# A change to a kernel

A Trainium2 kernel in raw Bass. Each change is traced through the code before it is run; then its result is given, and at the end why.

## The inputs

From the reference program:

~~~python
D_MODEL = 2048
BATCH = 1
SEQ = 256
DEPTH = 1
MIX_WIDTH = D_MODEL
GDN_WIDTH = MIX_WIDTH // 2
GDN_HEAD_DIM = 128
GDN_HEADS = GDN_WIDTH // GDN_HEAD_DIM
GDN_CHUNK = 64
CONV_WIDTH = 4
RG_WIDTH = MIX_WIDTH - GDN_WIDTH
RG_BLOCKS = 8
RG_BLOCK_DIM = RG_WIDTH // RG_BLOCKS
LRU_C = 8.0
N_GROUPS = 4
EXPERTS_PER_GROUP = 8
N_EXPERTS = N_GROUPS * EXPERTS_PER_GROUP
TOP_K = 2
EXPERT_FF = D_MODEL // 4
NORM_EPS = 1e-6
IN_COLS = 4 * GDN_WIDTH + 2 * GDN_HEADS + 2 * RG_WIDTH
kernel_name = "hymba_gdn_rglru_hmoe_block"
~~~

The reference program's inputs, by name, type and shape:

~~~text
x: float32 [1, 256, 2048]
norm_mix_w: float32 [1, 2048]
w_in: float32 [1, 2048, 6160]
gdn_conv_w: float32 [1, 4, 3072]
gdn_a_log: float32 [1, 8]
gdn_dt_bias: float32 [1, 8]
gdn_norm_w: float32 [1, 128]
rg_conv_w: float32 [1, 4, 1024]
rg_conv_b: float32 [1, 1024]
rg_w_rgate: float32 [1, 8, 128, 128]
rg_b_rgate: float32 [1, 1024]
rg_w_igate: float32 [1, 8, 128, 128]
rg_b_igate: float32 [1, 1024]
rg_lambda: float32 [1, 1024]
rg_norm_w: float32 [1, 1024]
w_out: float32 [1, 2048, 2048]
norm_ffn_w: float32 [1, 2048]
router_w_group: float32 [1, 2048, 4]
router_b_group: float32 [1, 4]
router_w_expert: float32 [1, 2048, 32]
router_b_expert: float32 [1, 32]
expert_w1: float32 [1, 32, 2048, 512]
expert_w3: float32 [1, 32, 2048, 512]
expert_w2: float32 [1, 32, 512, 2048]
norm_final_w: float32 [2048]
~~~

## The kernel

This version passes the check below. Parts that the changes do not touch are left out, as marked.

~~~python
from contextlib import ExitStack
import numpy as np
import concourse.bass as bass
from concourse import mybir
F32 = mybir.dt.float32
F32R = mybir.dt.float32r
I32 = mybir.dt.int32
BF16 = mybir.dt.bfloat16
U32 = mybir.dt.uint32
ALU = mybir.AluOpType
ACT = mybir.ActivationFunctionType
AX = mybir.AxisListType
P = 128
D = 2048
T = 256
NT = T // P
KD = D // P
NH = 8
# ... lines 19 to 27 left out
PIECE = 2048
RING = 3
# ... lines 30 to 32 left out
EPS = 1e-6
# ... lines 34 to 36 left out
HD2 = D // 2
# ... lines 38 to 42 left out
C_ID = 0
# ... lines 44 to 50 left out
C_END = C_SEL + 16
# ... lines 52 to 78 left out
        self.eng, self.sem, self.base, self.n = eng, sem, 0, 0
# ... lines 80 to 98 left out
def build(nc, ins, out, slots=SLOTS):
    (x, norm_mix_w, w_in, gdn_conv_w, gdn_a_log, gdn_dt_bias, gdn_norm_w, rg_conv_w, rg_conv_b, rg_w_rgate,
     rg_b_rgate, rg_w_igate, rg_b_igate, rg_lambda, rg_norm_w, w_out, norm_ffn_w, router_w_group,
     router_b_group, router_w_expert, router_b_expert, expert_w1, expert_w3, expert_w2, norm_final_w, const) = ins
    with ExitStack() as ctx:
        def sb(name, shape, dt=F32):
            return ctx.enter_context(nc.sbuf_tensor(name, shape, dt))
        def sem(name):
            return ctx.enter_context(nc.semaphore(name))
        bank = [ctx.enter_context(nc.psum_tensor(f"bank{i}", [P, 512], F32)) for i in range(8)]
        with ExitStack() as rounded:
# ... lines 110 to 112 left out
            wparts = sbr("w_parts", [P, RING, 2, PIECE])
# ... lines 114 to 124 left out
        cst = sb("cst", [P, C_END])
# ... lines 126 to 130 left out
            def take(self, *dims):
                n = int(np.prod(dims))
                a = self.ap[:, self.at:self.at + n]
                self.at += n
                assert self.at <= self.size, (self.at, self.size)
                if len(dims) == 1:
                    return a
                names = "abcd"[:len(dims)]
                return a.rearrange(f"p ({' '.join(names)}) -> p {' '.join(names)}", **dict(zip(names, dims)))
        raw = fw[:, 0:RING * PIECE].rearrange("p (s n) -> p s n", s=RING)
# ... lines 141 to 186 left out
        eps_c = sb("eps_c", [P, 2])
# ... lines 188 to 191 left out
        xn = mixT[:, :, :].rearrange("p (t k) i -> p t (k i)", t=NT)
        R0 = Region(fw[:, RING * PIECE:], 6144)
        junk = R0.take(D)
        wba = R0.take(KD, 16)
        vec = R0.take(2, P)
# ... lines 197 to 203 stand in the diff
        gk = R0.take(NT, NH)
        bt = R0.take(NT, NH)
        alog = R0.take(NH)
        ealog = R0.take(NH)
        dtb = R0.take(NH)
        junkd = hT[:, 0:4, :].rearrange("p a b -> p (a b)")
        below = cst[:, C_TRI:C_TRI + P]
        sel = cst[0:32, C_SEL:C_SEL + 16]
        x2 = fw[:, 8192:12288].rearrange("p (t d) -> p t d", t=NT)
        hn_hi = [fw_r[:, D:2 * D], fw_r[:, 2 * D:3 * D]]
        hn_lo = [misc_r[:, 0:D], fw_r[:, 0:D]]
        px = fw_r[:, 6144:8192].rearrange("p (q k t) -> p q k t", q=2, k=4)
        wfin = fw[:, 0:D]
        ahead = [fw[:, 6144:8192], spare[:, :]]
        rw = cst[:, C_BIG:C_BIG + KD * 36].rearrange("p (k n) -> p k n", k=KD)
        rb = cst[:, C_BIG + KD * 36:C_BIG + KD * 36 + 36]
        R4 = Region(misc[:, D:], 640)
# ... lines 221 to 253 left out
        junk2 = fw[:, D:2 * D]
        junk3 = cst[:, C_BIG + KD * 36 + 36:C_BIG + KD * 36 + 548]
        ident = cst[:, C_ID:C_ID + P]
        ones = cst[:, C_ONE:C_ONE + P]
        FIRST = (0, 1, 4, 5, 6, 0, 1, 4)
        s_cst = sem("s_cst")
# ... lines 260 to 265 stand in the diff
        s_tok = sem("s_tok")
        s_bu = sem("s_bu")
        s_gk = sem("s_gk")
        s_vec = sem("s_vec")
        s_wba = sem("s_wba")
        s_win = [sem(f"s_win{b}") for b in range(RING)]
        s_high = sem("s_high")
        s_restD = sem("s_restD")
        s_hH = sem("s_hH")
        s_hL = sem("s_hL")
# ... lines 276 to 284 left out
        s_xss = sem("s_xss")
        s_xh = sem("s_xh")
        s_xT = sem("s_xT")
        s_ba = sem("s_ba")
# ... lines 289 to 291 left out
        s_alog = sem("s_alog")
# ... lines 293 to 401 left out
        w_in_v = w_in[0].rearrange("(k p) n -> p k n", p=P)
        BLOCK_COL = [0, GW, 2 * GW, 3 * GW, 4 * GW + 2 * NH, 5 * GW + 2 * NH]
        x_v = x[0].rearrange("(t p) d -> p t d", p=P)
        w_out_v = w_out[0].rearrange("(k p) n -> p k n", p=P)
        out_v = out[0].rearrange("(t p) d -> p t d", p=P)
# ... lines 407 to 415 stand in the diff
                sp.dma_start(raw[:, b % RING].rearrange("p (k n) -> p k n", k=KD),
                             w_in_v[:, :, bass.ds(h * P + BLOCK_COL[b], P)]).then_inc(s_win[b % RING], 16)
            def load_rg(h):
                sp.dma_start(rgw[:, 0, :], rg_w_rgate[0, h]).then_inc(s_rgw, 16)
                sp.dma_start(rgw[:, 1, :], rg_w_igate[0, h]).then_inc(s_rgw, 16)
            for b in range(6):
                if b >= RING:
                    slot_free(b)
                load_block(0, b)
# ... lines 425 to 431 stand in the diff
            sp.wait_ge(s_barow, 1)
# ... lines 433 to 440 stand in the diff
                        sp.wait_ge(s_D, h)
# ... lines 442 to 447 stand in the diff
                             w_out_v[:, c * 4:c * 4 + 4, n * 512:(n + 1) * 512]).then_inc(s_win[m % RING], 16)
                if m == RING - 1:
                    sp.wait_ge(s_prm, 1)
                    sp.dma_start(x2, x_v).then_inc(s_x2r, 16)
                    sp.dma_start(ffnp[:, :], norm_ffn_w[0].rearrange("(p k) -> p k", k=KD)).then_inc(s_ffnp, 16)
                if m == 10:
# ... lines 454 to 457 left out
                    sp.dma_start(rb[:, 0:NG], router_b_group.broadcast_to([P, NG])).then_inc(s_rw, 16)
                    sp.dma_start(rb[:, NG:], router_b_expert.broadcast_to([P, NE])).then_inc(s_rw, 16)
# ... lines 460 to 471 left out
            sp.dma_start(ahead[0], expert_piece(AHEAD, 0)[:, 0:D]).then_inc(s_ahead, 16)
            sp.wait_ge(s_mix, 2 * NH)
            sp.dma_start(ahead[1], expert_piece(AHEAD, 0)[:, D:D + 1024]).then_inc(s_ahead, 16)
# ... lines 475 to 479 left out
            with sp.Fori(0, rounds) as r:
                with sp.Fori(1, AHEAD) as e:
# ... lines 482 to 489 left out
                with sp.Fori(AHEAD + 1, NE - 1) as e:
# ... lines 491 to 496 left out
                for c, landed in ((slice(0, D), s_ew[2:4]), (slice(D, 2 * D), s_ewl)):
# ... lines 498 to 509 left out
            sp.dma_start(wfin, norm_final_w.rearrange("(a d) -> a d", a=1).broadcast_to([P, D])).then_inc(s_wfin, 16)
            for i in range(2 * NT):
                c = slice(i % 2 * 1024, i % 2 * 1024 + 1024)
# ... lines 513 to 516 left out
        def _(pe):
            def mm(o, l, r, start, stop):
                return nc.tensor.matmul(o, l, r, start=start, stop=stop, skip_group_check=True)
            def tr(o, i, n=P):
                return nc.tensor.transpose(o, i, ident[0:n, 0:n])
            pe.wait_ge(s_id, 16)
# ... lines 523 to 542 stand in the diff
                    mm(bank[2][0:32, 0:T], wbp[:, k].rearrange("p q n -> p (q n)"), parts[:, 0, k, :], k == 0, k == KD - 1)
                    l = mm(bank[2][0:16, 0:T], wbp[:, k, 0, :], parts[:, 1, k, :], False, k == KD - 1)
                return l
            def token_major():
                pe.wait_ge(s_cst, 16)
# ... lines 548 to 551 left out
            def running_sums():
# ... lines 553 to 555 left out
                mm(bank[6][:, 0:16], ident, g, False, True)
                mm(bank[6][:, 16:24], ones, gk[:, 0, :], True, True)
                for t in range(NT):
                    o = bank[6][0:NH, T + t * P:T + (t + 1) * P]
                    mm(o, gk[:, t, :], below, True, False)
                    l = mm(o, gk[:, t, :], ident, False, True)
                l.then_inc(s_tokT, 1)
            def wait_piece(g):
                pe.wait_ge(s_restD, g + 1)
            def project(h):
                for b in range(6):
# ... lines 567 to 570 left out
                    w = wparts[:, b % RING].rearrange("p a (k n) -> p a k n", k=KD)
                    for k in range(KD):
                        if isinstance(h, int) and h == 0 and b == 0 and k % 2 == 0:
                            pe.wait_ge(s_hL, k // 2 + 1)
# ... lines 575 to 590 left out
            def values(h):
                pe.wait_ge(s_aq, h + 1)
                pe.wait_ge(s_silu, h * 3 + 3)
                for t in range(NT):
                    l = tr(bank[5][:, t * P:(t + 1) * P], cq[:, 2, t * P:(t + 1) * P])
# ... lines 596 to 602 left out
            def norms(h):
                pe.wait_ge(s_on, h + 1)
                for t in range(NT):
                    l = tr(bank[7][:, T + t * P:T + (t + 1) * P], on[:, t, :])
# ... lines 607 to 610 left out
            def heads(h, fill, last_done, nxt):
# ... lines 612 to 648 left out
                mm(bank[7][:, P:T], A[:, 0, 1, :], yv[:, 0, :], False, False)
                fill(4)
                pe.wait_ge(s_r1, h + 1)
                mm(bank[5][:, 2 * P:3 * P], tt[:, 1, 1, :], yv[:, 1, :], True, True).then_inc(s_y1m, 1)
                fill(4)
# ... lines 654 to 668 stand in the diff
            for _ in steps:
                pass
            keys(0)
            gates(0)
            def body(i, first):
                steps = project(i)
                def fill(n):
                    for _ in range(n):
                        next(steps, None)
                heads(i - 1, fill, not first, i)
                keys(i)
                for _ in steps:
# ... lines 681 to 683 left out
            with pe.Fori(2, NH) as i:
                body(i, False)
            def wo(m, o, first, last, chunks=range(4)):
                n, c = WOUT[m]
                wait_piece(NH * 6 + m)
                w = wparts[:, m % RING].rearrange("p a (k n) -> p a k n", k=4)
                for k in chunks:
                    for t in range(NT):
# ... lines 692 to 700 left out
                        elif k == 3 and last and m < 8:
# ... lines 702 to 709 left out
            steps = early()
            share = iter((2, 3, 3, 4, 4, 2, 3, 2, 3, 3, 3, 2, 3, 3, 3, 3, 2))
            def fill_w(n):
                for _ in range(next(share)):
                    next(steps)
            heads(NH - 1, fill_w, True, None)
            square_sums(NH - 1)
            for _ in steps:
# ... lines 718 to 722 left out
            def transposes(n):
                pe.wait_ge(s_x2, n + 1)
                for k in range(4):
                    for t in range(NT):
                        l = tr(bank[2 * n + k // 2][:, (k % 2 * NT + t) * P:(k % 2 * NT + t + 1) * P],
# ... lines 728 to 752 left out
            def wo_last(t):
                for m in (14, 15):
                    c = WOUT[m][1]
                    wait_piece(NH * 6 + m)
                    w = wparts[:, m % RING].rearrange("p a (k n) -> p a k n", k=4)
                    for k in range(4):
# ... lines 759 to 764 left out
                        elif m == 15 and k == 3:
                            l.then_inc(s_wl, 1)
                        yield
            def transposes_last(t):
                pe.wait_ge(s_x3, t + 1)
                for k in range(4):
                    l = tr(bank[6 + t][:, k * P:(k + 1) * P], x2[:, t, (12 + k) * P:(13 + k) * P])
# ... lines 772 to 847 left out
            def combine(n, pair, t):
# ... lines 849 to 853 left out
                for i in range(t * 4, t * 4 + 4):
# ... lines 855 to 859 left out
                    c = slice(col % 2 * 512, col % 2 * 512 + 512)
                    mm(o, w, y_hi[:, col // 2, c], True, False)
                    mm(o, w, y_lo[col // 2][:, c], False, True).then_inc(s_comb, 1)
            def places(n, first):
# ... lines 864 to 866 left out
                for pair in range(2):
                    for v in range(2):
                        for t in range(NT):
                            l = tr(bank[6 + pair][:, (v * NT + t) * P:(v * NT + t + 1) * P],
# ... lines 871 to 877 left out
            def quad(n, q, first, last, ends=None, has_ahead=False):
                for j in range(QUAD):
# ... lines 880 to 902 left out
                    elif j == 2:
                        combine(n, 0, 0)
                    elif j == 3 and not last:
                        gates_next(pe.snap(n + 1))
                    pe.wait_ge(s_hs, e + 1)
                    for k in range(FC):
                        l = tr(bank[3][:, k * P:(k + 1) * P], hs.rearrange("p (f k) -> p k f", k=FC)[:, k])
# ... lines 910 to 924 left out
                    for which in range(2):
                        pe.wait_ge(s_ew[4 + which], e * 16 + 16)
                        w2 = ewp[4 + which].rearrange("p (k n) -> p k n", n=D)
                        for i in range(2):
                            for k in range(2 * which, 2 * which + 2):
                                for side in range(2):
                                    col = (side ^ (j % 2)) * HD2 + i * 512
# ... lines 932 to 936 left out
            with pe.Fori(0, rounds) as r:
                gather_first(pe.snap(r * NQUAD), r)
                quad(pe.snap(r * NQUAD), 0, True, False)
                with pe.Fori(1, AHEAD // QUAD) as q:
                    quad(pe.snap(r * NQUAD + q), q, False, False)
                quad(pe.snap(r * NQUAD + AHEAD // QUAD), AHEAD // QUAD, False, False, has_ahead=True)
                with pe.Fori(AHEAD // QUAD + 1, NQUAD - 1) as q:
# ... lines 944 to 948 left out
        def _(act):
# ... lines 950 to 957 left out
                  (vec[72:88, 1, :], norm_mix_w[0].rearrange("(h p) -> h p", p=P)),
                  (vec[88:89, 1, :], gdn_norm_w),
                  (vec[89:105, 1, :], norm_ffn_w[0].rearrange("(h p) -> h p", p=P))]
            for to, of in rv:
                act.dma_start(to, of).then_inc(s_vec, 16)
# ... lines 963 to 976 stand in the diff
                    act.wait_ge(s_proj, g - RING + 1)
# ... lines 978 to 983 stand in the diff
                for k in range(2):
# ... lines 985 to 994 stand in the diff
            act.activation(ealog, alog, ACT.Exp)
            def beta_decay():
                act.wait_ge(s_ba, 1)
                act.activation(bas[0:32, :], bank[2][0:32, 0:T], ACT.Copy).then_inc(s_bas, 1)
            def beta_decay_exp():
                act.wait_ge(s_bu, 1)
                act.activation(bt, bank[6][:, 32:64].rearrange("p (t n) -> p t n", t=NT)[:, :, 0:NH], ACT.Tanh, scale=0.5)
                act.activation(eu, uu, ACT.Exp, scale=-1.0).then_inc(s_bath, 1)
            def decay_rows():
                act.wait_ge(s_tokT, 1)
                act.activation(rows[:, 0:NT], bank[6][0:NH, T:].rearrange("p (t i) -> p t i", t=NT), ACT.Copy)
                act.activation(rows[:, NT], bank[6][0:NH, T + P:], ACT.Copy).then_inc(s_barow, 1)
            def evac(h, b):
                act.wait_ge(s_proj, h * 6 + b + 1)
                src = bank[b % 2][:, 0:T]
                if b == 3:
                    act.activation(thz, src, ACT.Tanh, scale=0.5)
                act.activation((th[:, 0], th[:, 1], th[:, 2], zr, xr, gg)[b], src, ACT.Copy).then_inc(s_evac, 1)
            def tanh_half(h, b):
                act.wait_ge(s_conv, h * 3 + b + 1)
                act.activation(th[:, b], cq[:, b], ACT.Tanh, scale=0.5).then_inc(s_th, 1)
            def squares(h):
                act.wait_ge(s_silu, h * 3 + 2)
                act.activation(sq, cq[:, 0, :], ACT.Square).then_inc(s_sq2, 1)
            def decays(h):
                act.wait_ge(s_gbm, h + 1)
                for q, bias in ((0, Q_NG), (1, Q_OFF), (2, Q_NG + 1)):
                    l = act.activation(Dk[:, q], gb[:, q], ACT.Exp, bias=pc[:, bias:bias + 1])
                l.then_inc(s_D, 1)
            def out_squares(h):
                act.wait_ge(s_o, h + 1)
                for t in range(NT):
                    l = act.activation(junk1, bank[7][:, t * P:(t + 1) * P], ACT.Square, accum_out=oss[:, t:t + 1])
                    link(l)
            def roots(h):
                act.wait_ge(s_w, h + 1)
                for t in range(NT):
                    l = act.activation(fr[:, t:t + 1], oss[:, t:t + 1], ACT.Sqrt, scale=1.0 / HD, bias=cqc[:, t:t + 1])
                l.then_inc(s_rt, 1)
                act.wait_ge(s_ssy, h + 1)
                act.activation(sqy, bank[6][:, 0:T], ACT.Sqrt, bias=eps_c[:, 0:1]).then_inc(s_yrt, 1)
            def scaled(h):
                act.wait_ge(s_f, h + 1)
                for t in range(NT):
                    l = act.activation(on[:, t, :], bank[7][:, t * P:(t + 1) * P], ACT.Copy, scale=fi[:, t:t + 1])
                l.then_inc(s_on, 1)
            def values(h):
                act.wait_ge(s_vT, h + 1)
                act.wait_ge(s_sdk, h + 1)
                for t in range(NT):
                    l = act.activation(vt[:, t, :], bank[5][:, t * P:(t + 1) * P], ACT.Copy, scale=sdk[:, t:t + 1])
                l.then_inc(s_vt, 1)
            def gates(h):
                act.wait_ge(s_rgmm, h + 1)
                act.wait_ge(s_ph, h + 1)
                act.activation(lru[:, 0], bank[6][:, 0:T], ACT.Tanh, scale=0.5, bias=ph_bias(0)).then_inc(s_ri, 1)
                act.activation(lru[:, 1], bank[6][:, T:], ACT.Tanh, scale=0.5, bias=ph_bias(1)).then_inc(s_ri, 1)
            def gelu_square(h):
                act.wait_ge(s_evac, h * 6 + 6)
                act.activation(gl2, gg, ACT.Square, scale=GELU_C ** 0.5).then_inc(s_gsq, 1)
            def factors(h):
                act.wait_ge(s_la, h + 1)
                act.activation(lru[:, 3], lru[:, 2], ACT.Exp)
                act.activation(lru[:, 4], lru[:, 2], ACT.Exp, scale=2.0)
                act.activation(lru[:, 5], lru[:, 2], ACT.Tanh).then_inc(s_a, 1)
                act.wait_ge(s_gv, h + 1)
                act.activation(gl2, gl2, ACT.Tanh, scale=GELU_S).then_inc(s_gth, 1)
            def key_norms(h):
                act.wait_ge(s_k1, h + 1)
                act.activation(sdk[:, :], k1[:, :], ACT.Sqrt).then_inc(s_sdk, 1)
                act.wait_ge(s_m2, h + 1)
                act.activation(lru[:, 4], lru[:, 5], ACT.Sqrt, scale=-1.0).then_inc(s_mu, 1)
            def y_square(h):
                act.wait_ge(s_y, h + 1)
                act.activation(sqy, yb, ACT.Square, scale=0.5 * QSCALE).then_inc(s_sqy, 1)
            def heads(h, between):
                between(0)
                for lv in range(1, LEVELS):
                    act.wait_ge(s_P, h * (LEVELS - 1) + lv)
                    act.activation(pm, bank[3][:, T:].rearrange("p (t i) -> p t i", t=NT), ACT.Copy).then_inc(s_Pc, 1)
                    between(lv)
                act.wait_ge(s_y0m, h + 1)
                act.activation(yv[:, 0, :], bank[5][:, 0:P], ACT.Copy).then_inc(s_y0, 1)
                between(LEVELS)
                act.wait_ge(s_y1m, h + 1)
                act.activation(yv[:, 2, :], bank[5][:, 2 * P:3 * P], ACT.Copy).then_inc(s_y1, 1)
# ... lines 1081 to 1084 left out
            beta_decay()
            high(3, 0, 2)
# ... lines 1087 to 1089 left out
            high(4, 1, 2)
# ... lines 1091 to 1093 left out
            high(5, 2, 2)
# ... lines 1095 to 1154 left out
            act.activation(px[:, 0], mixT[:, 0:4, :], ACT.Copy).then_inc(s_mixH, 1)
# ... lines 1156 to 1158 left out
            def mix_high():
                act.wait_ge(s_proj, NH * 6)
                for lo, hi in ((8, 12),):
                    act.activation(parts[:, 0, lo:hi, :], mixT[:, lo:hi, :], ACT.Copy).then_inc(s_mixH, 1)
            def mix_high_late():
                act.wait_ge(s_mix, 2 * NH - 2)
                for lo, hi in ((4, 7), (12, 15)):
                    act.activation(parts[:, 0, lo:hi, :], mixT[:, lo:hi, :], ACT.Copy).then_inc(s_mixH, 1)
# ... lines 1167 to 1199 left out
            def high_rows(t, lo, hi):
                act.activation(hn_hi[t].rearrange("q (k p) -> q k p", k=KD)[:, :, lo:hi],
                               x2[:, t].rearrange("q (p k) -> q k p", k=KD)[:, :, lo:hi], ACT.Copy).then_inc(s_hnH, 1)
            act.wait_ge(s_tri, 1)
            def row_squares(n, t):
                act.activation(junk3, x2[:, t, n * 512:(n + 1) * 512], ACT.Square,
                               accum_out=sums[:, t, n:n + 1]).then_inc(s_sums, 1)
                act.wait_ge(s_sums, n * NT + t + 1)
            for n in range(3):
# ... lines 1209 to 1213 left out
                if n == 2:
                    act.wait_ge(s_restD, NH * 6 + 14)
                    high_rows(0, 0, 96)
                act.wait_ge(s_h2mm, n + 1)
                for i in range(2):
                    l = act.activation(hT[:, 4 * n + 2 * i:4 * n + 2 * i + 2, :],
                                       bank[2 * n + i][:, :].rearrange("p (k i) -> p k i", k=2), ACT.Copy)
                l.then_inc(s_h2T, 1)
            act.wait_ge(s_restD, NH * 6 + 15)
            high_rows(1, 0, 96)
            for t in range(NT):
# ... lines 1225 to 1227 left out
                act.activation(hT[:, 12:16, t * P:(t + 1) * P], bank[6 + t][:, :].rearrange("p (k i) -> p k i", k=4),
                               ACT.Copy).then_inc(s_h2T, 1)
                act.wait_ge(s_sumd, t + 1)
                act.activation(stat[:, 2 + t:3 + t], stat[:, t:t + 1], ACT.Sqrt, scale=1.0 / D, bias=eps_c[:, 0:1])\
# ... lines 1232 to 1234 left out
            for t in range(NT):
                act.activation(le[:, t, 0:NG], lg[:, t, 0:NG], ACT.Exp, bias=gts[:, t, 0:1],
                               accum_out=gts[:, t, 1:2])
# ... lines 1238 to 1242 left out
            def gate_slots(n):
                act.wait_ge(s_gsm, n + 1)
                for side in range(2):
                    rows = slice(side * 64, side * 64 + SLOTS)
                    l = act.activation(gs[rows, :].rearrange("p (a b) -> p a b", b=2),
                                       bank[7][rows, 0:8].rearrange("p (a b) -> p a b", b=4)[:, :, 2 * side:2 * side + 2],
                                       ACT.Copy)
                l.then_inc(s_gs, 1)
            def gathered(n, banks):
                for g in (1, 3, 5, 7):
                    act.wait_ge(s_xg, n * 8 + g + 1)
                    for c in range(2):
                        l = act.activation(xT[:, 2 * g + c, :], bank[banks[g]][:, c * T:(c + 1) * T], ACT.Copy,
                                           scale=ffnp[:, 2 * g + c:2 * g + c + 1])
                    l.then_inc(s_xeA, 1)
            def quad(n, last):
                for j in range(QUAD):
# ... lines 1260 to 1263 left out
                    act.activation(hs, bank[2][:, :], ACT.Copy, scale=gs[:, j:j + 1]).then_inc(s_hs, 1)
                    act.wait_ge(s_HT, e + 1)
                    act.activation(eth, bank[3][:, :].rearrange("p (k i) -> p k i", k=FC)[:, :, 0:SLOTS],
                                   ACT.Tanh, scale=0.5).then_inc(s_eth, 1)
                    if j == 1:
                        act.wait_ge(s_placeT_mm, n + 1)
                        for pair in range(2):
                            l = act.activation(placeT[:, pair].rearrange("p v t -> p (v t)"), bank[6 + pair][:, :],
                                               ACT.Copy)
# ... lines 1273 to 1277 left out
                    for i in range(2):
# ... lines 1279 to 1282 left out
                        for side in range(2):
                            act.activation(y_hi[side * 64:side * 64 + 64, side ^ (j % 2), i * 512:(i + 1) * 512],
                                           bank[4 + i][side * 64:side * 64 + 64, :], ACT.Copy).then_inc(s_yeA, 1)
            with act.Fori(0, rounds) as r:
                gathered(act.snap(r * NQUAD), FIRST)
                gate_slots(act.snap(r * NQUAD))
                with act.Fori(0, NQUAD - 1) as q:
                    quad(act.snap(r * NQUAD + q), False)
                quad(act.snap(r * NQUAD + (NQUAD - 1)), True)
            act.activation(stat[:, 6:7], eps_c[:, 0:1], ACT.Sqrt)
            for t in range(NT):
                act.wait_ge(s_add[t], rounds * (4 * NP))
                link(act.activation(junk2, x2[:, t], ACT.Square, accum_out=stat[:, t:t + 1]))
                act.activation(stat[:, 2 + t:3 + t], stat[:, t:t + 1], ACT.Sqrt, scale=1.0 / D,
                               bias=eps_c[:, 0:1]).then_inc(s_frt, 1)
        @block.vector
        def _(dve):
            link = Link(dve, l_dve)
            V = nc.vector
            def log1p(out_, u, tmp, x2_, r_):
                link(V.tensor_scalar(tmp, u, 2.0, None, ALU.add))
                link(V.reciprocal(r_, tmp))
                link(V.tensor_tensor(tmp, u, r_, ALU.mult))
                link(V.tensor_tensor(x2_, tmp, tmp, ALU.mult))
                link(V.tensor_scalar(r_, x2_, 2.0 / 15, None, ALU.mult))
                for c in (13, 11, 9, 7, 5, 3):
                    link(V.scalar_tensor_tensor(r_, r_, 2.0 / c, x2_, ALU.add, ALU.mult))
# ... lines 1310 to 1325 stand in the diff
            def rest(g, slot):
# ... lines 1327 to 1332 stand in the diff
                    l = V.scalar_tensor_tensor(parts[:, 1, 2 * k2 + k, :], bank[k2 if k2 < 7 else 1][:, k * T:(k + 1) * T],
# ... lines 1334 to 1344 stand in the diff
                            0.5, None, ALU.mult)
# ... lines 1346 to 1352 stand in the diff
                dve.wait_ge(s_tok, 1)
                dve.wait_ge(s_alog, 32)
                link(V.tensor_tensor(zz[:, 0:NT], bank[6][:, 32:64].rearrange("p (t n) -> p t n", t=NT)[:, :, NH:],
                                     all_tokens(dtb), ALU.add))
                V.scalar_tensor_tensor(uu, zz, -1.0, zz, ALU.mult, ALU.max).then_inc(s_bu, 1)
            def decay_steps():
                dve.wait_ge(s_bath, 1)
                log1p(lp, eu, lt1, lt2, sp3)
                link(V.scalar_tensor_tensor(sp3, zz, 0.0, lp, ALU.max, ALU.add))
                V.scalar_tensor_tensor(gk, sp3[:, 0:NT], -1.0, all_tokens(ealog), ALU.mult, ALU.mult).then_inc(s_gk, 1)
                V.tensor_scalar(prm[:, Q_LAM, :], sp3[:, NT, :], -0.5 * 8.0, None, ALU.mult)
                V.tensor_scalar(prm[:, Q_BETA:Q_BETA + NT, :], bt, 0.5, 0.5, ALU.mult, ALU.add)
            def decay_columns():
# ... lines 1366 to 1368 left out
                V.tensor_tensor(prm[:, Q_OFF, :], prm[:, Q_NG, :], bank[6][:, 16:24], ALU.add).then_inc(s_prm, 1)
            def conv_taps(h, o, src, q, step):
                for j in range(TAPS - 1, -1, -1):
                    s = TAPS - 1 - j
                    if s == 0:
                        if q == "rx":
                            i = V.tensor_scalar(o, src, pc[:, Q_RGC + j:Q_RGC + j + 1], pc[:, Q_CB:Q_CB + 1],
                                                ALU.mult, ALU.add)
# ... lines 1377 to 1379 left out
                    else:
                        w = pc[:, Q_RGC + j:Q_RGC + j + 1] if q == "rx" else pc[:, j * 3 + q:j * 3 + q + 1]
                        i = V.scalar_tensor_tensor(o[:, s:], src[:, 0:T - s], w, o[:, s:], ALU.mult, ALU.add)
# ... lines 1383 to 1393 left out
            def silu(h, b):
                dve.wait_ge(s_th, h * 3 + b + 1)
                V.scalar_tensor_tensor(cq[:, b], th[:, b], 1.0, cq[:, b], ALU.add, ALU.mult).then_inc(s_silu, 1)
# ... lines 1397 to 1399 left out
            def silu_z(h):
                V.scalar_tensor_tensor(sz, thz, 1.0, zr, ALU.add, ALU.mult)
# ... lines 1402 to 1404 left out
            def gates(h):
                dve.wait_ge(s_gsq, h + 1)
                V.scalar_tensor_tensor(gl2, gl2, 1.0, gg, ALU.add, ALU.mult).then_inc(s_gv, 1)
                dve.wait_ge(s_ri, h * 2 + 2)
                V.tensor_scalar(lru[:, 2], lru[:, 0], 1.0, ph[:, Q_LAM:Q_LAM + 1], ALU.add, ALU.mult).then_inc(s_la, 1)
            def factors(h):
                dve.wait_ge(s_gth, h + 1)
                link(V.scalar_tensor_tensor(gg, gl2, 1.0, gg, ALU.add, ALU.mult))
                dve.wait_ge(s_a, h + 1)
                V.scalar_tensor_tensor(lru[:, 5], lru[:, 4], 1.0, lru[:, 5], ALU.add, ALU.mult).then_inc(s_m2, 1)
            def weights(h):
                dve.wait_ge(s_k1, h + 1)
                link(V.reciprocal(rk[:, :], k1[:, :]))
                link(V.tensor_tensor(wk[:, :], rk[:, :], ph[:, Q_BETA:Q_BETA + NT], ALU.mult))
            def norm_sums(h):
                dve.wait_ge(s_kk, h + 1)
                for t, gram in enumerate((bank[5][:, T:T + P], bank[4][:, P:T])):
                    l = V.tensor_tensor_reduce(kjunk[:, t, :], gram, ident, 1.0, 4 * EPS, ALU.mult, ALU.add, k1[:, t:t + 1])
                l.then_inc(s_k1, 1)
            def invert(h):
                dve.wait_ge(s_rt, h + 1)
                V.reciprocal(fi[:, :], fr[:, :]).then_inc(s_f, 1)
            def finish(h, rgn):
# ... lines 1428 to 1431 left out
                V.reciprocal(sqy, sqy).then_inc(s_yr, 1)
# ... lines 1433 to 1435 left out
            def system(h):
# ... lines 1437 to 1441 left out
                V.scalar_tensor_tensor(A[:, :, 2, :], bank[4][:, 0:T].rearrange("p (b i) -> p b i", b=2), wk[:, 1:2],
                                       Dk[:, 2:3, :].broadcast_to([P, 2, P]), ALU.mult, ALU.mult).then_inc(s_aa, 1)
                dve.wait_ge(s_aa, h + 1)
                m0 = cst[:, C_LV:C_LV + P].rearrange("p (a i) -> p a i", a=1).broadcast_to([P, NT, P])
                idb_ = ident.rearrange("p (a i) -> p a i", a=1).broadcast_to([P, NT, P])
                link(V.tensor_tensor(atm[:, 0], A[:, 1, 0:3:2, :], m0, ALU.mult))
                V.tensor_tensor(tt[:, 1], idb_, atm[:, 0], ALU.subtract).then_inc(s_X, 1)
# ... lines 1449 to 1454 left out
            def query_norms(h):
                dve.wait_ge(s_ssm, h + 1)
                V.tensor_scalar(cqc[:, :], bank[4][:, T + NT:T + 2 * NT], 4.0 * HD * EPS, 16.0 * HD * EPS * EPS,
                                ALU.mult, ALU.add).then_inc(s_w, 1)
                dve.wait_ge(s_w, h + 1)
            def heads(h, between):
                LU = LEVELS - 1
                between(0)
                for lv in range(1, LEVELS):
                    dve.wait_ge(s_U, h * LU + lv)
                    u = bank[2][:, :].rearrange("p (b t i) -> p b t i", b=2, t=NT)
                    if lv < LU - 1:
                        V.tensor_tensor(tt[:, 0], tt[:, 0], u[:, 0], ALU.subtract).then_inc(s_T, 1)
# ... lines 1468 to 1470 left out
                    elif lv == LU - 1:
                        V.tensor_tensor(tt, tt, u, ALU.subtract).then_inc(s_T, 1)
                    else:
                        dve.wait_ge(s_T, h * LU + LU)
                        V.tensor_tensor(tt[:, 1], tt[:, 1], u[:, 1], ALU.subtract).then_inc(s_X, 1)
# ... lines 1476 to 1478 left out
                V.tensor_tensor(yv[:, 1, :], vt[:, 1, :], bank[5][:, P:2 * P], ALU.subtract).then_inc(s_r1, 1)
# ... lines 1480 to 1554 left out
            V.tensor_tensor(px[:, 1], mixT[:, 0:4, :], px[:, 0], ALU.subtract).then_inc(s_mixL, 1)
# ... lines 1556 to 1567 left out
            def add_early(n):
                for t in range(NT):
# ... lines 1570 to 1573 left out
                    V.tensor_tensor(x2[:, t, n * 512:(n + 1) * 512], x2[:, t, n * 512:(n + 1) * 512],
                                    bank[t][:, :], ALU.add).then_inc(s_x2e[t], 1)
# ... lines 1576 to 1632 left out
            def add_last(t):
# ... lines 1634 to 1637 left out
                V.tensor_tensor(x2[:, t, 1536:], x2[:, t, 1536:], bank[6 + t][:, :], ALU.add).then_inc(s_x3, 1)
            def row_sum(t):
                dve.wait_ge(s_sums, 3 * NT + t + 1)
                V.tensor_reduce(stat[:, t:t + 1], sums[:, t, :], AX.X, ALU.add).then_inc(s_sumd, 1)
            def row_rstd(t):
                dve.wait_ge(s_hss, t + 1)
                V.reciprocal(stat[:, 4 + t:5 + t], stat[:, 2 + t:3 + t]).then_inc(s_rstd, 1)
# ... lines 1645 to 1713 left out
            V.tensor_tensor(ohs, oh[:, 0], oh[:, 1], ALU.add).then_inc(s_oh, 1)
            V.tensor_tensor(gts[:, :, 2:3], m8[:, :, 1:2], m8[:, :, 0:1], ALU.subtract).then_inc(s_gex, 1)
# ... lines 1716 to 1721 left out
            def seats(q, t):
                blocks = pickr[:, t].rearrange("p a (b s) -> p a b s", b=3)[:, :, 0:2, 0:CAP]
# ... lines 1724 to 1747 left out
            V.tensor_reduce(cnt[:, 1:2], turns, AX.X, ALU.add).then_inc(s_cnt, 1)
# ... lines 1749 to 1777 left out
            def adds(n, pair, tiles=range(NT)):
                m = dve.snap(n * 2 + pair)
                for i in range(tiles[0] * 4, tiles[-1] * 4 + 4):
# ... lines 1781 to 1783 left out
                    V.tensor_tensor(x2c, x2c, bank[COMB[i % 4]][:, :], ALU.add).then_inc(s_add[t], 1)
            def quad(n, q, first, last):
                b3 = bank[3][:, :].rearrange("p (k i) -> p k i", k=FC)
                for j in range(QUAD):
# ... lines 1788 to 1793 left out
                    V.scalar_tensor_tensor(eth, eth, 1.0, b3[:, :, 0:SLOTS], ALU.add, ALU.mult).then_inc(s_u, 1)
# ... lines 1795 to 1808 left out
                    for i in range(2):
                        for side in range(2):
                            half = side ^ (j % 2)
                            rows, cols = slice(side * 64, side * 64 + 64), slice(i * 512, (i + 1) * 512)
# ... lines 1813 to 1836 left out
        def _(pool):
            G = nc.gpsimd
            def heads(h):
                pool.wait_ge(s_aa, h + 1)
                for lv in range(1, LEVELS):
                    m = cst[:, C_LV + lv * P:C_LV + (lv + 1) * P].rearrange("p (a i) -> p a i", a=1)
                    G.tensor_tensor(atm[:, lv], A[:, 1, 0:3:2, :], m.broadcast_to([P, NT, P]), ALU.mult).then_inc(s_atm, 1)
            pool.wait_ge(s_cst, 16)
            big = cst[:, C_BIG:C_BIG + P].rearrange("p (a i) -> p a i", a=1).broadcast_to([P, NT, P])
            def decay_mask(h):
                pool.wait_ge(s_gb, h * 16 + 16)
                G.tensor_tensor(gb[:, 0:3:2, :], gb[:, 0:3:2, :], big, ALU.add).then_inc(s_gbm, 1)
            decay_mask(0)
            G.tensor_copy(tri_one[:, :], cst[:, C_TRI:C_TRI + 2 * P]).then_inc(s_tri, 1)
# ... lines 1851 to 1859 left out
            G.tensor_tensor(hn_lo[1].rearrange("q (k p) -> q k p", k=KD)[:, :, 96:P],
                            x2[:, 1].rearrange("q (p k) -> q k p", k=KD)[:, :, 96:P],
                            hn_hi[1].rearrange("q (k p) -> q k p", k=KD)[:, :, 96:P], ALU.subtract).then_inc(s_hnL, 1)
# ... lines 1863 to 1883 left out
~~~

## The check

Each version is built for the chip and then run in the instruction-level simulator with its race detector on. The run must end, and the outputs must be finite and agree with the reference within bounds. A version can fail by a data race, a semaphore race, a deadlock, NaN or inf, wrong values, a read of memory that it has not written, or a refusal by the build. The simulator fills memory that was never written with NaN and refuses most reads of bytes that still belong to an earlier tile.

## Change 1, to the kernel above

~~~diff
--- before.py
+++ after.py
@@ -197,7 +197,6 @@
         wbp_at = RING * PIECE + R0.at
         R0.take(KD * 32)
         wbp = fw_r[:, wbp_at:wbp_at + KD * 32].rearrange("p (k q n) -> p k q n", k=KD, q=2)
-        dg = R0.take(NT, P)
         st = R0.take(12)
         bas = R0.take(T)
         zz, uu, eu, lp, lt1, lt2, sp3 = (R0.take(NT + 1, NH) for _ in range(7))
@@ -260,6 +259,8 @@
         s_x = [sem(f"s_xin{i}") for i in range(2)]
         s_id = sem("s_id")
         s_xsum = sem("s_xsum")
+        s_xr = sem("s_xr")
+        s_xhA = sem("s_xhA")
         s_wbH = sem("s_wbH")
         s_wbL = sem("s_wbL")
         s_bas = sem("s_bas")
@@ -407,9 +408,9 @@
         CAP = slots
         @block.sync
         def _(sp):
+            sp.dma_start(cst[:, 0:P], const[:, 0:P]).then_inc(s_id, 16)
             for t in range(NT):
                 sp.dma_start(xn[:, t], x_v[:, t]).then_inc(s_x[t], 16)
-            sp.dma_start(cst[:, 0:P], const[:, 0:P]).then_inc(s_id, 16)
             def slot_free(g):
                 sp.wait_ge(s_restD, g - RING + 1)
             def load_block(h, b):
@@ -425,7 +426,11 @@
                 if b == 0:
                     sp.dma_start(wba, w_in_v[:, :, 4 * GW:4 * GW + 2 * NH]).then_inc(s_wba, 16)
                     sp.dma_start(cst[:, P:], const[:, P:]).then_inc(s_cst, 16)
+                    sp.dma_start(alog, gdn_a_log.broadcast_to([P, NH])).then_inc(s_alog, 16)
+                    sp.dma_start(dtb, gdn_dt_bias.broadcast_to([P, NH])).then_inc(s_alog, 16)
             load_rg(0)
+            slot_free(6)
+            load_block(1, 0)
             def load_decay(h):
                 sp.dma_start(gb.rearrange("p a b -> p (a b)"),
                              rows_d[bass.ds(h, 1), :].broadcast_to([P, 3 * P])).then_inc(s_gb, 16)
@@ -433,8 +438,8 @@
             sp.dma_start(rows_d, rows.rearrange("p a b -> p (a b)")).then_inc(s_rows, 16)
             sp.wait_ge(s_rows, 16)
             load_decay(0)
-            with sp.Fori(1, NH) as h:
-                for b in range(6):
+            def load_head(h, blocks):
+                for b in blocks:
                     slot_free(h * 6 + b)
                     load_block(h, b)
                     if b == 2:
@@ -442,6 +447,9 @@
                         load_decay(h)
                 sp.wait_ge(s_rgmm, h)
                 load_rg(h)
+            load_head(1, range(1, 6))
+            with sp.Fori(2, NH) as h:
+                load_head(h, range(6))
             for m, (n, c) in enumerate(WOUT):
                 slot_free(NH * 6 + m)
                 sp.dma_start(raw[:, m % RING].rearrange("p (k n) -> p k n", k=4),
@@ -523,20 +531,25 @@
             pe.wait_ge(s_vec, 16 * 10)
             tr(bank[7][:, 0:96], vec[0:96, 0, :], 96)
             tr(bank[7][:, 96:201], vec[0:105, 1, :], 105).then_inc(s_vecT, 1)
-            def scaled_T(k2, t):
+            def transposed(k2, t):
                 for k in range(2):
-                    l = mm(bank[k2 if k2 < 7 else 1][:, (k * NT + t) * P:(k * NT + t + 1) * P],
-                           xn[:, t, (2 * k2 + k) * P:(2 * k2 + k + 1) * P], dg[:, t, :], True, True)
+                    l = tr(bank[k2 if k2 < 7 else 1][:, (k * NT + t) * P:(k * NT + t + 1) * P],
+                           xn[:, t, (2 * k2 + k) * P:(2 * k2 + k + 1) * P])
                 return l
             for t in range(NT):
-                pe.wait_ge(s_xh, t + 1)
                 for k2 in range(7):
-                    l = scaled_T(k2, t)
+                    if k2 == 0:
+                        pe.wait_ge(s_xh, 2 * t + 1)
+                    elif k2 == 4 and t == 0:
+                        pe.wait_ge(s_xh, 2)
+                    elif k2 == 4:
+                        pe.wait_ge(s_xhA, 1)
+                    l = transposed(k2, t)
                     if t == NT - 1:
                         l.then_inc(s_xT, 1)
             pe.wait_ge(s_hL, 2)
             for t in range(NT):
-                l = scaled_T(7, t)
+                l = transposed(7, t)
             l.then_inc(s_xT, 1)
             def beta_decay(ks):
                 for k in ks:
@@ -654,15 +667,17 @@
                 pe.wait_ge(s_y1, h + 1)
                 mm(bank[7][:, P:T], A[:, 0, 2, :], yv[:, 2, :], False, True).then_inc(s_o, 1)
                 fill(8)
-            pe.wait_ge(s_wbL, 1)
-            pe.wait_ge(s_hL, 4)
-            beta_decay(range(0, 8))
             steps = project(0)
-            for n in range(6 * KD):
+            for k in range(KD):
                 next(steps)
-                if n == KD - 1:
-                    beta_decay(range(8, KD)).then_inc(s_ba, 1)
-                elif n == KD + 7:
+                if k == 3:
+                    pe.wait_ge(s_wbL, 1)
+                if k % 4 == 3:
+                    l = beta_decay(range(k - 3, k + 1))
+            l.then_inc(s_ba, 1)
+            for n in range(KD, 6 * KD):
+                next(steps)
+                if n == KD + 7:
                     token_major()
                 elif n == 3 * KD - 1:
                     running_sums()
@@ -963,14 +978,14 @@
             act.wait_ge(s_init, 1)
             act.activation(st[:, 8:9], eps_c[:, 0:1], ACT.Sqrt)
             act.wait_ge(s_x[0], 16)
-            link(act.activation(junk, xn[:, 0], ACT.Square, accum_out=st[:, 0:1]))
-            act.activation(st[:, 4:5], st[:, 0:1], ACT.Sqrt, scale=1.0 / D, bias=eps_c[:, 0:1]).then_inc(s_xss, 1)
+            link(act.activation(junk[:, 0:HD2], xn[:, 0, 0:HD2], ACT.Square, accum_out=st[:, 0:1]))
+            act.wait_ge(s_xsum, 1)
+            act.activation(st[:, 4:5], st[:, 0:1], ACT.Sqrt, scale=1.0 / D, bias=st[:, 2:3]).then_inc(s_xss, 1)
             act.wait_ge(s_x[1], 16)
-            link(act.activation(junk[:, 0:HD2], xn[:, 1, 0:HD2], ACT.Square, accum_out=st[:, 1:2]))
-            act.wait_ge(s_xsum, 1)
-            act.activation(st[:, 5:6], st[:, 1:2], ACT.Sqrt, scale=1.0 / D, bias=st[:, 2:3]).then_inc(s_xss, 1)
-            act.dma_start(alog, gdn_a_log.broadcast_to([P, NH])).then_inc(s_alog, 16)
-            act.dma_start(dtb, gdn_dt_bias.broadcast_to([P, NH])).then_inc(s_alog, 16)
+            link(act.activation(junk, xn[:, 1], ACT.Square, accum_out=st[:, 1:2]))
+            act.activation(st[:, 5:6], st[:, 1:2], ACT.Sqrt, scale=1.0 / D, bias=eps_c[:, 0:1]).then_inc(s_xss, 1)
+            act.wait_ge(s_xr, 1)
+            act.activation(xn[:, 1, HD2:], xn[:, 1, HD2:], ACT.Copy, scale=st[:, 7:8]).then_inc(s_xhA, 1)
             def high(g, slot, use, halves=(0, 1)):
                 act.wait_ge(s_win[slot], use * 16)
                 if not (isinstance(g, int) and g < RING):
@@ -978,6 +993,7 @@
                 for i in halves:
                     cols = slice(i * PIECE // 2, (i + 1) * PIECE // 2)
                     act.activation(wparts[:, slot, 0, cols], raw[:, slot, cols], ACT.Copy).then_inc(s_high, 1)
+            high(0, 0, 1)
             act.wait_ge(s_par, 1)
             for k2 in range(KD // 2):
                 act.wait_ge(s_xT, k2 + 1)
@@ -985,10 +1001,9 @@
                     l = act.activation(parts[:, 0, 2 * k2 + k, :], bank[k2 if k2 < 7 else 1][:, k * T:(k + 1) * T], ACT.Copy,
                                        scale=mixw[:, 2 * k2 + k:2 * k2 + k + 1])
                 l.then_inc(s_hH, 1)
-                if k2 == 3:
+                if k2 == 1:
                     act.wait_ge(s_wba, 16)
                     act.activation(wbp[:, :, 0, :], wba, ACT.Copy).then_inc(s_wbH, 1)
-                    high(0, 0, 1)
             high(1, 1, 1)
             high(2, 2, 1)
             act.wait_ge(s_alog, 32)
@@ -1310,16 +1325,17 @@
                 link(V.scalar_tensor_tensor(out_, r_, 2.0, tmp, ALU.add, ALU.mult))
             V.memset(eps_c[:, 0:1], EPS)
             V.memset(eps_c[:, 1:2], 4 * EPS).then_inc(s_init, 1)
+            dve.wait_ge(s_x[0], 16)
+            xh = xn[:, 0, HD2:]
+            V.tensor_tensor_reduce(junkd, xh, xh, 1.0 / D, EPS, ALU.mult, ALU.add, st[:, 2:3]).then_inc(s_xsum, 1)
             dve.wait_ge(s_xss, 1)
             link(V.reciprocal(st[:, 6:7], st[:, 4:5]))
-            dve.wait_ge(s_id, 16)
-            V.tensor_scalar(dg[:, 0], ident, st[:, 6:7], None, ALU.mult).then_inc(s_xh, 1)
-            dve.wait_ge(s_x[1], 16)
-            xh = xn[:, 1, HD2:]
-            V.tensor_tensor_reduce(junkd, xh, xh, 1.0 / D, EPS, ALU.mult, ALU.add, st[:, 2:3]).then_inc(s_xsum, 1)
+            for c in (slice(0, HD2), slice(HD2, D)):
+                V.tensor_scalar(xn[:, 0, c], xn[:, 0, c], st[:, 6:7], None, ALU.mult).then_inc(s_xh, 1)
             dve.wait_ge(s_xss, 2)
-            link(V.reciprocal(st[:, 7:8], st[:, 5:6]))
-            V.tensor_scalar(dg[:, 1], ident, st[:, 7:8], None, ALU.mult).then_inc(s_xh, 1)
+            V.reciprocal(st[:, 7:8], st[:, 5:6]).then_inc(s_xr, 1)
+            dve.wait_ge(s_xr, 1)
+            V.tensor_scalar(xn[:, 1, 0:HD2], xn[:, 1, 0:HD2], st[:, 7:8], None, ALU.mult).then_inc(s_xh, 1)
             dve.wait_ge(s_vecT, 1)
             V.tensor_copy(mixw[:, :], bank[7][:, 168:184]).then_inc(s_par, 1)
             dve.wait_ge(s_par, 1)
@@ -1327,6 +1343,13 @@
                 dve.wait_ge(s_high, g * 2 + 2)
                 V.tensor_tensor(wparts[:, slot, 1, :], raw[:, slot, :], wparts[:, slot, 0, :],
                                 ALU.subtract).then_inc(s_restD, 1)
+            def rest_halves(g):
+                for i in range(2):
+                    cols = slice(i * PIECE // 2, (i + 1) * PIECE // 2)
+                    dve.wait_ge(s_high, g * 2 + i + 1)
+                    l = V.tensor_tensor(wparts[:, g, 1, cols], raw[:, g, cols], wparts[:, g, 0, cols], ALU.subtract)
+                l.then_inc(s_restD, 1)
+            rest_halves(0)
             for k2 in range(KD // 2):
                 dve.wait_ge(s_hH, k2 + 1)
                 for k in range(2):
@@ -1334,11 +1357,11 @@
                                                mixw[:, 2 * k2 + k:2 * k2 + k + 1], parts[:, 0, 2 * k2 + k, :],
                                                ALU.mult, ALU.subtract)
                 l.then_inc(s_hL, 1)
-                if k2 == 3:
+                if k2 == 1:
                     dve.wait_ge(s_wbH, 1)
                     V.tensor_tensor(wbp[:, :, 1, :], wba, wbp[:, :, 0, :], ALU.subtract).then_inc(s_wbL, 1)
-                    rest(0, 0)
-            rest(1, 1)
+            rest_halves(1)
+            rest(2, 2)
             V.tensor_scalar(zz[:, NT, :], bank[7][:, 152:160], -1.0, None, ALU.mult)
             V.tensor_copy(prm[:, 0:Q_BR, :], bank[7][:, 0:Q_BR * NH].rearrange("p (q h) -> p q h", h=NH))
             V.tensor_scalar(prm[:, Q_BR:Q_LAM, :], bank[7][:, Q_BR * NH:Q_LAM * NH].rearrange("p (q h) -> p q h", h=NH),
@@ -1346,7 +1369,6 @@
             V.tensor_scalar(prm[:, Q_RGN, :], bank[7][:, 160:168], 0.5, None, ALU.mult)
             V.tensor_scalar(gnw[:, :], bank[7][:, 184:185], 0.5, None, ALU.mult)
             link(V.tensor_copy(ffnw[:, :], bank[7][:, 185:201]))
-            rest(2, 2)
             def all_tokens(a):
                 return a.rearrange("p (a h) -> p a h", a=1).broadcast_to([P, NT, NH])
             def decay_inputs():
~~~

### Trace

1. Hunks in diff order.
 - `dg` leaves `R0`, so later `R0` names move down 256 columns.
 - `s_xr` and `s_xhA` are new semaphores.
 - SP loads `cst[:, 0:P]` first, then `x`.
 - SP takes over `alog` and `dtb` and prefetches `load_block(1, 0)`; the head loop is split into `load_head`.
 - PE: `scaled_T` by `dg` becomes a plain `tr` of `xn`, with waits on `s_xh` 1, 2, 3 and `s_xhA` 1.
 - PE: `beta_decay` (bank 2) moves into the first block of `project(0)`, in groups of four k; the wait `s_hL` 4 goes.
 - ACT: tile 0's squares are halved, tile 1's are whole; ACT scales `xn[:, 1, HD2:]`; `high(0, 0, 1)` moves ahead of the drain loop; `wbp` high moves to `k2 == 1`.
 - DVE: reduction on tile 0, in-place scaling of `xn`, `rest_halves`, `wbp` low at `k2 == 1`, `rest(2, 2)` earlier.

2. Statistics. DVE writes `st[:, 2:3]` with half of tile 0's sum over D, plus EPS, and raises `s_xsum`. ACT waits `s_xsum` 1, then uses it as bias in the `Sqrt` that writes `st[:, 4:5]`. Tile 1 squares all 2048 columns with bias `eps_c`. Both expressions equal mean square plus EPS. All of `st[:, 2:3]`, `4:8` is written before it is read.

3. In-place scaling. Could DVE overwrite `xn[:, 0]` while ACT still squares it? `s_xss` 1 comes from the `Sqrt` that reads the linked accumulator, so the square has finished; DVE's own reduction precedes it through `s_xsum`. For tile 1, `s_xss` 2 follows the full square. ACT then writes columns 1024 on and DVE columns 0 to 1023: disjoint. ACT's scale operand `st[:, 7:8]` is behind `s_xr` 1, and DVE waits `s_xr` 1 itself before using it.

4. Transpose waits. `s_xh` counts 1 and 2 from tile 0's halves and 3 from tile 1's first half. PE asks `2 * t + 1`: 1 for t=0, 3 for t=1. At `k2 == 4` the block columns start at 8 * 128 = 1024, and PE asks 2, or `s_xhA` 1. `transposed(7, t)` comes after all these in PE order. Each read of `xn` is covered. The operands are SBUF fp32 with a PSUM fp32 output, and `ident` lies in `cst[:, 0:P]`, behind `s_id`.

5. SP order. `slot_free(6)` waits `s_restD` 4, the release of piece 3, before `load_block(1, 0)` refills slot 0. Then the Fori covers heads 2 to 7, and `load_head(1, range(1, 6))` covers the rest of head 1. `s_barow` is waited on after the prefetch; piece 3's rest needs pieces 0 to 3 converted, none of which waits on `s_barow`. `s_alog` still reaches 32 from two DMAs. No cycle shows here.

6. Piece conversion. `high(0, 0, 1)` raises `s_high` to 1, 2; `rest_halves(0)` waits 1 then 2 and raises `s_restD` to 1. `rest_halves(1)` waits 3, 4; `rest(2, 2)` waits 6. ACT reaches `high(1)` after its drain loop; that loop needs `s_xT` 8, whose transposes need `s_hL` 2, raised by DVE before `rest_halves(1)`. No hang.

7. Drain of the transposes. `k2` writes `bank[k2 if k2 < 7 else 1]`, all 512 columns: offsets 0, 128, 256, 384. ACT reads bank `k2` and raises `s_hH`; DVE then reads the same bank and raises `s_hL` to `k2 + 1`. Thus bank 2 is free only at `s_hL` 3.

8. New place of `beta_decay`. It writes `bank[2][0:32, 0:T]` with start at k == 0. PE now runs `next(steps)` four times (k = 0 to 3). The visible waits are `pe.wait_ge(s_hL, k // 2 + 1)` at even k: k=0 asks 1, k=2 asks 2. k=4, which would ask 3, has not run. Then `pe.wait_ge(s_wbL, 1)` and `beta_decay(range(k - 3, k + 1))`. Its operands `parts` 0 to 3 are ready at `s_hL` 2. Is bank 2 drained?

9. `s_wbL` comes from DVE under `if k2 == 1`, immediately after `s_hL` 2. DVE's read of bank 2 belongs to the next trip, `k2 = 2`, after that increment. ACT's copy out of bank 2 likewise follows its `k2 == 1` write of `wbp`, which raised `s_wbH`. So neither `s_wbL` 1 nor `s_hL` 2 covers the reads of bank 2. The removed `pe.wait_ge(s_hL, 4)` was what covered them.

10. Could a left-out line in `project` help? Lines 567 to 570 and 575 to 590 are not printed. The per-k `s_hL` waits are explicit, and the old driver's count of KD steps per block fits one yield per k. The `s_restD` 1 of piece 0 is raised before the drain loop. No printed line raises the order to `s_hL` 3.

11. Effect. PE writes partitions 0 to 31, columns 0 to 255 of bank 2 while ACT and then DVE read the transposed block there. The Trainium skill's PSUM page makes a TensorE write and a VectorE or ScalarE access to one bank and quadrant a collision, and asks for a semaphore by bank. The later groups (k = 7, 11, 15) come after the bank is drained, so only the first group is exposed. The values of `parts` 4 could also be damaged.

12. Other banks. `project(0)` b=0 writes bank 0 after `s_hL` 1, which frees it. `token_major` and `running_sums` come after k=15, with `s_hL` 8.

13. Forecast. Values may also go wrong, but that depends on timing; the unordered write to bank 2 against the `k2 = 2` reads holds on every schedule, so the race detector should report it first.

Verdict before the run: it fails with a data race (chance of passing: 7 in 100).

### Result

The version failed with a data race.

~~~text
PsumBankConflict: PSUM bank conflict (core 0): PE WRITE(bank2) and the earlier Activation READ(bank2) both use PSUM bank 2, partitions 0-31, and nothing orders them: the earlier instruction is Activation instruction #25 and engine PE is only synchronized with Activation instructions through #23.
Prior Instruction I-4705 : ACT Activation out=[dt.float32r@act_parts_set+1280:[[8192, 128], [1, 256]]] in=[dt.float32@bank2_set+256:[[512, 128], [1, 256]], 0, dt.float32@mixw_set+5:[[16, 128], [1, 1]], 0] func=ActivationFunctionType.Copy  update:S[s_hH]++1
Current Instruction I-494 :  PE Matmult wait:S[s_wbL]>=1 out=[dt.float32@bank2_set:[[512, 32], [1, 256]]] in=[dt.float32r@act_parts_set:[[8192, 128], [1, 256]], dt.float32r@fw_r_set+8704:[[12288, 128], [1, 32]]] start_tensor_calc=True stop_tensor_calc=False tile_size=(128, 32) tile_position=(0, 0) 
~~~

## Trying a fix

Steps 8 and 9 found this. The PE Matmult waiting `s_wbL` >= 1 writes bank 2; Activation #25, reading `bank2_set+256` with `mixw_set+5`, is the `k2 == 2` copy, beyond the ordered #23. PE needs `s_hL` 3, which covers that copy and DVE's bank 2 reads.

~~~diff
--- before.py
+++ after.py
@@ -673,4 +673,5 @@
                 if k == 3:
                     pe.wait_ge(s_wbL, 1)
+                    pe.wait_ge(s_hL, 3)
                 if k % 4 == 3:
                     l = beta_decay(range(k - 3, k + 1))
~~~

DVE raises `s_hL` to 3 after its bank 2 reads, and those wait for `s_hH` 3, so both readers are ordered before the first `beta_decay` write. No cycle arises: the `k2 == 2` drain needs only `s_xT` 3, raised before `project(0)`. Bank 1 is already covered, since k = 14 asks `s_hL` 8 before block 1. The remaining risk is a second fault in left-out lines, around the prefetch or the moved `R0` names. Chance of passing: 87 in 100.

The patched version passed the check.

The pass confirms that the added wait cures the race; the patched version was not run on a chip. Of PE's work, only the first `beta_decay` group gains a wait for the `k2 == 2` drain, since the k = 4 step asks `s_hL` 3 anyway. By the printed waits, running that group after the k = 4 step would also order it. "needs only `s_xT` 3" is false: ACT also waits `s_win[0]` 16, `s_par` 1 and `s_wba` 16, and DVE `s_high` 2 and `s_wbH` 1; none needs `project(0)`.

## Why change 1 failed

The deciding rule, on the Trainium skill's PSUM page, is that two engines on one bank and quadrant need an order, whichever columns they touch. In the passing kernel `pe.wait_ge(s_hL, 4)` stood before `beta_decay`, one more than the 3 that frees bank 2.

On a chip (not run) an overlap would be a `PSUM_COLLISION`, and a matmul landing before DVE's read would also spoil the low part of k = 4.

The trace in hindsight. Steps 8 and 9 decided it, and they hold but for the last sentence of step 9, which is too narrow: in the passing kernel `s_wbL` 1 was raised under `if k2 == 3`, after the `k2 == 2` reads, so that wait covered them too until the change moved it to `k2 == 1`. The first result settles the doubt of step 10: the left-out lines of `project` supply no wait that orders bank 2 by k = 3; the one-yield-per-k reading there was inferred from the old driver. Step 11 names ACT and DVE reads; the message names the ACT one, and the printed code leaves the DVE reads equally unordered. Step 5 rests partly on left-out ACT, DVE and PE lines for piece 3; the patched version passed with that prefetch in place.

To carry over. When matmuls are moved earlier into a PSUM bank that other engines still use, check that the waits left on PE cover every earlier access to that bank in the quadrants the matmuls write, since an operand being ready does not show that the output bank is free.
